# A change to a kernel

A Trainium2 kernel in Tile. Each change is traced through the code before it is run; then its result is given, and at the end why.

## The inputs

From the reference program:

~~~python
D_MODEL = 1024
BATCH = 1
SEQ = 256
DEPTH = 1
MEM_LEN = 256
EPS = 1e-6
S5_WIDTH = 512
S5_GROUP = 16
S5_GROUPS = S5_WIDTH // S5_GROUP
S5_STATE = 64
SGU_WIDTH = 1024
SGU_HEADS = 8
SGU_HEAD_DIM = SGU_WIDTH // SGU_HEADS
CHUNK = 128
XATTN_HEADS = 4
XATTN_HEAD_DIM = D_MODEL // XATTN_HEADS
D_FF = ((8 * D_MODEL // 3 + 255) // 256) * 256
OFF_U = S5_WIDTH
OFF_V = OFF_U + SGU_WIDTH
OFF_GA = OFF_V + SGU_WIDTH
OFF_GB = OFF_GA + D_MODEL
IN_COLS = OFF_GB + D_MODEL
DEPTH_2 = 2
GRID_W = 64
CTX_LEN = 256
HEAD_DIM = 64
BRANCH_WIDTH = D_MODEL // 2
FOURIER_GROUP_DIM = 64
FOURIER_GROUPS = BRANCH_WIDTH // FOURIER_GROUP_DIM
CONV_WIDTH = BRANCH_WIDTH
CONV_KERNEL = 31
GQA_Q_HEADS = BRANCH_WIDTH // HEAD_DIM
GQA_GROUP = 4
GQA_KV_HEADS = GQA_Q_HEADS // GQA_GROUP
DIFF_QK_DIM = HEAD_DIM
DIFF_V_DIM = 2 * HEAD_DIM
DIFF_HEADS = BRANCH_WIDTH // DIFF_V_DIM
N_BRANCH = 4
FFN_HIDDEN = -(-8 * D_MODEL // (3 * 256)) * 256
ROPE_BASE = 10000.0
Q_BLOCK = 128
LN_EPS = 1e-5
def setup_inputs(seed=0):
    out = dict(first_inputs(seed))
    for name, value in second_inputs(seed + 1).items():
        if name != "x":
            out[name + "_2"] = value
    return out
def setup_inputs(seed=0):
    import zlib
    import numpy as np
    out = dict(_drawn_inputs(seed))
    spreads = {}
    factors = {'mix_norm_g': 4.762,
     's5_lam_re': 8.0,
     's5_lam_im': 3.506,
     's5_log_step': 3.547,
     's5_b_re': 4.925,
     's5_b_im': 4.935,
     's5_c_re': 4.946,
     's5_c_im': 4.872,
     'sgu_ln_g': 8.0,
     'sgu_ln_b': 8.0,
     'sgu_bias': 7.574,
     'xattn_norm_g': 8.0,
     'mem_norm_g': 8.0,
     'ffn_norm_g': 3.892,
     'norm_mix_2': 8.0,
     'conv_b_2': 8.0,
     'conv_ln_g_2': 8.0,
     'conv_ln_b_2': 8.0,
     'q_norm_2': 8.0,
     'k_norm_2': 8.0,
     'lam_q1_2': 4.222,
     'lam_k1_2': 3.076,
     'lam_q2_2': 3.802,
     'lam_k2_2': 5.47,
     'diff_norm_2': 8.0,
     'norm_ffn_2': 6.851,
     'final_norm_2': 2.904}
    for name, (base, spread) in spreads.items():
        noise = np.random.default_rng([zlib.crc32(name.encode()), seed]).standard_normal(out[name].shape)
        drawn = base * np.exp(spread * noise) if base else spread * noise
        out[name] = __import__('jax').numpy.asarray(drawn.astype(out[name].dtype))
    for name, factor in factors.items():
        out[name] = (out[name] * factor).astype(out[name].dtype)
    return out
~~~

## The kernel

This version passes the check below. Parts that the changes do not touch are left out, as marked.

~~~python
import math
from contextlib import ExitStack
import numpy as np
import concourse.bass as bass
import concourse.tile as tile
from concourse import mybir
from concourse._compat import with_exitstack
F32 = mybir.dt.float32
F32R = mybir.dt.float32r
I32 = mybir.dt.int32
AF = mybir.ActivationFunctionType
ALU = mybir.AluOpType
ADD, SUB, MUL, MAX = ALU.add, ALU.subtract, ALU.mult, ALU.max
# ... lines 14 to 23 left out
WMAX = 1024
# ... lines 25 to 101 left out
def _prep(a):
# ... lines 103 to 133 left out
    for l in range(2):
# ... lines 135 to 142 left out
        o[f"ada{l}"] = np.ascontiguousarray(a["w_ada_2"][l].T)
# ... lines 144 to 150 left out
class Prog:
    def __init__(self, ctx, tc, t, voff, dbg):
        self.ctx, self.tc, self.nc, self.t, self.voff, self.dbg = ctx, tc, tc.nc, t, voff, dbg
        pool = lambda name, bufs, **k: ctx.enter_context(tc.tile_pool(name=name, bufs=bufs, **k))
# ... lines 155 to 162 left out
        self.due, self.mod, self.chain = 0, {}, None
# ... lines 164 to 171 left out
    def extra(self, es, pages):
        self.pxp = es.enter_context(self.tc.tile_pool(name="more", bufs=pages))
    def res(self, name, dt=F32):
        return self.rp.tile([128, PAGE], dt, tag="res", bufs=2, name=name)
# ... lines 176 to 179 left out
        return self.pgp.tile([128, PAGE], dt, tag="pg", name=name)
# ... lines 181 to 186 left out
    def t512(self, name, dt=F32, tag="n"):
        return self.tp.tile([128, 512], dt, tag=tag, bufs=self.NT[tag], name=name)
# ... lines 189 to 191 left out
    def ps(self, name, tag="pm"):
        return self.pp.tile([128, 512], F32, tag=tag, bufs=self.NP[tag], name=name)
# ... lines 194 to 203 left out
    def ts(self, out, a, s1, s2, op0, op1=None):
        if op1 is None:
# ... lines 206 to 211 left out
    def wload(self, src, kc, full=False):
        nc = self.nc
        n = src.shape[-1]
        if full:
            w = self.load(self.wp.tile([128, WMAX], F32, tag="wl", name="wf", bufs=3)[:, :n], src)
            return w.rearrange("p (k n) -> p k n", k=kc)
        raw = self.wp.tile([128, WMAX], F32, tag="wr", name="wr", bufs=3)[:, :n]
        nc.sync.dma_start(out=raw, in_=src)
        hi = self.wp.tile([128, WMAX], F32R, tag="wh", name="wh", bufs=3)[:, :n]
        lo = self.wp.tile([128, WMAX], F32R, tag="wl", name="wl", bufs=3)[:, :n]
        nc.scalar.copy(hi, raw)
        self.tt(lo, raw, hi.bitcast(F32), SUB)
# ... lines 224 to 233 left out
    def proj_fm(self, parts, rhs, n_tok, evac, blocks=None, tiles=None, groups=None, full=False, first=None):
        nt = parts[0][0].shape[3] // parts[0][1] // 128
        ks = [(p, b, k) for p, (src, kc) in enumerate(parts) for b in range(src.shape[1]) for k in range(kc)]
        whole = groups is None
        if whole:
            per = 512 // n_tok
            if tiles is None:
                tiles = [(c, j) for c in (range(parts[0][0].shape[0]) if blocks is None else blocks) for j in range(nt)]
            groups = [[(c, j, 0, n_tok) for c, j in tiles[i:i + per]] for i in range(0, len(tiles), per)]
        use = {}
        for gi, grp in enumerate(groups):
            for x in grp:
                use[x[0]] = gi
        w = {} if first is None else {(0, 0, 0): first}
        for gi, grp in enumerate(groups):
# ... lines 249 to 251 left out
            for jj, (c, j, _, _) in enumerate(grp):
                s = slice(j * 128, j * 128 + 128)
                for ki, (p, b, k) in enumerate(ks):
# ... lines 255 to 270 left out
    def proj_wide(self, parts, rhs, evac, blocks=None):
        nc = self.nc
        nt = parts[0][0].shape[3] // parts[0][1] // 128
        for c in range(parts[0][0].shape[0]) if blocks is None else blocks:
# ... lines 275 to 277 left out
            for j in range(nt):
# ... lines 279 to 281 left out
                for k, (h, l) in enumerate(ks):
# ... lines 283 to 306 left out
    def rsqrt(self, x, n, eps, chained=False):
# ... lines 308 to 314 left out
        for _ in range(3):
# ... lines 316 to 321 left out
    def ssq_add(self, st, hv, g=None):
# ... lines 323 to 325 left out
        def square(out):
            if g is None:
# ... lines 328 to 332 left out
        if w == 256:
            q = self.tp.tile([128, 256], F32, tag="q", bufs=2, name="q")
# ... lines 335 to 356 left out
    def means(self, st, parts):
        st["ps"] = st["share"]["ps"] if st["share"] else self.ps("ss", st["tag"])
        c = st["col"]
        for tt in range(2):
            for j, a in enumerate(parts):
# ... lines 362 to 366 left out
    def bcast_rows(self, cols, out=None):
        nc = self.nc
        if out is None:
# ... lines 370 to 374 left out
    def norm_apply(self, hk, rb, g, hi, lo, shift=None):
# ... lines 376 to 379 left out
        if shift is None:
# ... lines 381 to 385 left out
    def norm256(self, h, g, name, st, page=None, rb=None):
        if rb is None:
# ... lines 388 to 417 left out
    def sincos(self, x, n):
        tl = lambda nm: self.sp.tile([128, 64], F32, tag="sm", name=nm)[:, :n]
        k, r, u, s, c = tl("sk"), tl("sr"), tl("su"), tl("ss"), tl("sc")
# ... lines 421 to 436 left out
        for _ in range(2):
# ... lines 438 to 461 left out
    def s5_tables(self):
# ... lines 463 to 496 left out
        B = [s5.tile([128, 32, 16], F32, name=f"B{i}") for i in range(2)]
# ... lines 498 to 500 left out
        tmp = [self.t512("bt", F32, "e").rearrange("p (g c) -> p g c", g=32) for _ in range(4)]
        kb = [x.unsqueeze(2).broadcast_to([128, 32, 16]) for x in (kr, ki)]
        bb = [self.bc[i].rearrange("p (g c) -> p g c", g=32) for i in range(2)]
        self.cmul(B, bb, kb, tmp)
        wide = lambda nm: self.t512(nm, F32, "e")
        for (o0, a0, n, b0) in ((2, 1, 1, 1), (3, 1, 2, 2), (5, 1, 4, 4)):
            tmp = [wide("qt")[:, :n * 32].rearrange("p (k g) -> p k g", k=n) for _ in range(4)]
# ... lines 508 to 522 left out
        for _ in range(3):
# ... lines 524 to 537 left out
        for m in (1, 2, 4, 8, 16):
            bb = [x.unsqueeze(2).broadcast_to([128, 32, m]) for x in (ec, es)]
            A = [E[i][:, :, 0:m] for i in range(2)]
            tmp = [wide("rt")[:, :m * 32].rearrange("p (g k) -> p g k", k=m) for _ in range(4)]
            self.cmul([E[i][:, :, m:2 * m] for i in range(2)], A, bb, tmp)
# ... lines 543 to 552 left out
    def s5_F(self, gq):
        nc = self.nc
        F = [self.s5b.tile([128, 4, 9, 16], F32, tag="F", bufs=4, name=f"F{i}") for i in range(2)]
# ... lines 556 to 562 left out
        t1, t3 = [self.t512("ft", F32, "h").rearrange("p (g t c) -> p g t c", g=4, t=8) for _ in range(2)]
# ... lines 564 to 596 left out
    def s5_E(self, gq):
# ... lines 598 to 600 left out
        bb = [self.B[i][:, g].unsqueeze(2).broadcast_to(sh) for i in range(2)]
        pb = [self.PE[i][:, g].unsqueeze(3).broadcast_to(sh) for i in range(2)]
        v4 = lambda x: x.rearrange("p (g t c) -> p g t c", g=4, t=8)
        t1, t3 = [v4(self.s5b.tile([128, 512], F32, tag="et", name="et")) for _ in range(2)]
        E = [self.t512("E", F32, "e") for i in range(2)]
        self.tt(t1, bb[1], pb[1], MUL, nc.gpsimd)
        self.tt(t3, bb[1], pb[0], MUL, nc.gpsimd)
        self.tt(v4(E[0]), bb[0], pb[0], MUL)
        self.tt(v4(E[1]), bb[0], pb[1], MUL)
# ... lines 610 to 620 left out
    def s5_states(self, xa2):
# ... lines 622 to 646 left out
        for hf in range(2):
            V = self.pp.tile([128, 2, 512], F32, tag="sc", bufs=1, name="V")
# ... lines 649 to 667 left out
            if X is None:
# ... lines 669 to 687 left out
            for i, op in ((0, SUB), (1, ADD)):
                a, b = [v3(self.s5b.tile([128, 512], F32, tag="et", name="mt")) for _ in range(2)]
# ... lines 690 to 771 left out
        wh, wl = [x[:, 0] for x in self.wload(self.t["sgu_w"], 1)]
# ... lines 773 to 799 left out
    def first_mixer(self, h, x, room):
        nc, t = self.nc, self.t
        with ExitStack() as es:
            self.sp = es.enter_context(self.tc.tile_pool(name="small", bufs=16))
            self.s5 = es.enter_context(self.tc.tile_pool(name="s5", bufs=1))
            self.s5b = es.enter_context(self.tc.tile_pool(name="s5b", bufs=2))
            self.s5a = es.enter_context(self.tc.tile_pool(name="s5a", bufs=1))
# ... lines 807 to 825 left out
            rbs = self.tp.tile([128, 256], F32, tag="q", bufs=2, name="rbs")
# ... lines 827 to 873 left out
            _run(self.proj_fm([(t["w_xa"], 8)], full, 256, ev_xa, full=True, first=w0))
            self.bc = []
            bc = self.res("bc")
            for i, n in enumerate(("s5_bre", "s5_bim", "s5_cre", "s5_cim")):
# ... lines 878 to 883 left out
            _weave((st, 6, 18), (c, 1, 6))
            _weave((st, 1), (lags, 1, 6), (c, 1, 4))
            _weave((lags, 1), (c, 1, 8))
        room()
        _weave((out, 1, 9), (c, 1, 9))
        _run(out)
        _run(c)
    def first_merge(self, h, mn):
# ... lines 892 to 899 left out
        _run(self.proj_fm([(t["w_pa"], 4)], self.k256(self.ya), 256, ev_pa))
        mn = mn()
        st = self.stats()
        _run(self.proj_fm([(t["w_out"], 8)], self.k256((mh, ml)), 256, self.ev_add(h, 0.5, st), groups=self.tail(256)))
        return st, mn
    def ev_add(self, h, scale, st, also=None):
        def ev(n0, cnt, pv, t0=0):
# ... lines 907 to 909 left out
            if also is not None:
# ... lines 911 to 916 left out
    def xattn(self, h, st, mn, later):
# ... lines 918 to 929 left out
        _run(self.proj_fm([(t["w_k"], 8)], self.k256(mn), 256, ev_to(kp)))
        hn = self.norm256(h, self.v("xat_g"), "hx", st, rb=rb)
        lhs = lambda k, tt: tuple(mn[i][:, k * 256 + tt * 128:k * 256 + tt * 128 + 128] for i in range(2))
        _run(self.proj_tm(t["w_v"], 4, lhs, (0, 1), ev_v))
# ... lines 934 to 954 left out
        for i, _ in enumerate(self.proj_fm([(t["w_q"], 8)], self.k256(hn), 256, ev_to(qp))):
            self.fill(2)
            if i:
                next(hg)
        _run(hg)
        st = self.stats()
        _run(self.proj_fm([(t["w_xo"], 8)], self.k256(op), 256, self.ev_add(h, 1.0, st), groups=self.tail(256)))
        return st
    def scores(self, pair, nk, scale, turns=True):
        nc = self.nc
        ps = self.pp.tile([128, 2, 512], F32, tag="sc", bufs=1, name="sc")[:, :, :nk]
        n = len(pair[0][1])
        todo = [[(x, ps[:, x], q[i][a], k[i][b], i == a == b == 0, i == n - 1 and a == 1)
                 for i in range(n) for a, b in ((0, 0), (0, 1), (1, 0))] for x, (q, k) in enumerate(pair)]
# ... lines 969 to 973 left out
        es = [self.t512("e", F32, "e")[:, :nk] for _ in pair]
        for x, e in enumerate(es):
            nc.scalar.activation(e, ps[:, x], AF.Exp, bias=st[:, 2 + x:3 + x], scale=scale, accum_out=st[:, 4 + x:5 + x])
        nc.vector.reciprocal(st[:, 6:8], st[:, 4:6])
        return [(e, st[:, 6 + x:7 + x]) for x, e in enumerate(es)]
    def softmax(self, *args):
# ... lines 980 to 982 left out
        return [e for e, _ in out]
    def transposed(self, e, nkt, alloc):
# ... lines 985 to 987 left out
        for k0 in range(0, nkt, per):
            ps = self.ps("pT", "tr")
            for kk in range(per):
                for tt, x in enumerate(e):
# ... lines 992 to 997 left out
    def swiglu(self, gate, up, down, rhs, n_tok, pages, ev_down, thirds, lead=None, before_down=None):
# ... lines 999 to 1001 left out
        for ti, fs in enumerate(thirds):
# ... lines 1003 to 1006 left out
            def ev_g(n0, cnt, pv, t0=0, rb=None):
                if rb is not None:
# ... lines 1009 to 1015 left out
            def ev_u(n0, cnt, pv, t0=0, rb=None):
                v = gate_ps.pop((n0, t0))
                if rb is not None:
# ... lines 1019 to 1025 left out
            if ti == 0 and n_tok == 512:
                gu = [self.proj_fm([(w, 8)], rhs, n_tok, ev, groups=[[(0, 0, 0, 256)], [(0, 0, 256, 512)]])
                      for w, ev in ((gate, ev_g), (up, ev_u))]
                for _ in range(2):
                    for g in gu:
                        next(g)
                        yield
                _run(*gu)
                lo = 1
            for f in range(lo, len(fs), per):
                r, rb = lead if f == 0 and ti == 0 and lead else (rhs, None)
                blocks = fs[f:f + per]
                yield from self.proj_fm([(gate, 8)], r, n_tok, lambda *a: ev_g(*a, rb=rb), blocks=blocks)
                yield from self.proj_fm([(up, 8)], r, n_tok, lambda *a: ev_u(*a, rb=rb), blocks=blocks)
            r = lambda k: tuple(G[x][k // fpp][:, (k % fpp) * n_tok:(k % fpp + 1) * n_tok] for x in range(2))
            last = ti == len(thirds) - 1
            if last and before_down:
                before_down()
            yield from self.proj_fm(down(ti), r, n_tok, lambda *a: ev_down(ti, *a), groups=self.tail(n_tok) if last else None)
    def swiglu_wide(self, gate, up, down, rhs, page, ev_down, lead=None, before_down=None):
        nc = self.nc
        G = [page(i) for i in range(-(-NF // 4))]
        sums = {}
        def added(which, f, pv, rb):
            if f % 2 == 0:
                sums[which] = self.t512("sm", F32, "g")
            x = sums[which][:, f % 2 * 256:f % 2 * 256 + 256]
            nc.scalar.copy(x, pv[:, 1])
            self.tt(x, pv[:, 0], x, ADD)
            if rb is not None:
                self.tt(x, x, rb, MUL)
            return sums[which]
        def ev_g(f, pv, rb=None):
            x = added(0, f, pv, rb)
            if f % 2:
                th = self.t512("th", F32, "h")
                nc.scalar.activation(th, x, AF.Tanh, scale=0.5)
                self.stt(x, th, 1.0, x, ADD, MUL)
        def ev_u(f, pv, rb=None):
            x = added(1, f, pv, rb)
            if f % 2:
                self.tt(x, x, sums[0], MUL)
                g = G[f // 4].rearrange("p (f x n) -> p x f n", f=4, x=2)[:, :, f % 4 - 1:f % 4 + 1]
                self.split(x.rearrange("p (f n) -> p f n", f=2), g[:, 0], g[:, 1])
        for f in range(0, NF, 2):
            r, rb = lead if f == 0 and lead else (rhs, None)
            yield from self.proj_wide([(gate, 8)], r, lambda *a: ev_g(*a, rb=rb), [f, f + 1])
            yield from self.proj_wide([(up, 8)], r, lambda *a: ev_u(*a, rb=rb), [f, f + 1])
        if before_down:
            before_down()
        yield from self.proj_wide(down, lambda k: G[k // 4][:, k % 4 * 512:k % 4 * 512 + 512], ev_down)
    def hpair(self, name, page=None):
        x = [(page or self.page)(name, F32R) for _ in range(2)]
        at = lambda k: x[k // 4][:, k % 4 * 512:k % 4 * 512 + 512]
        return (lambda k: (at(k)[:, :256], at(k)[:, 256:])), at
    def ffn1(self, h, st, before_down):
        t = self.t
        g = self.v("ffn_g")
        nc = self.nc
        parts, raw = self.hpair("hr")
        for k in range(8):
            x, (hi, lo) = h[:, k * 256:k * 256 + 256], parts(k)
            nc.scalar.mul(hi, x, g[:, k:k + 1])
            self.stt(lo, x, g[:, k:k + 1], hi.bitcast(F32), MUL, SUB)
        rb = self.rs_bcast(st)
        parts, hn = self.hpair("hf")
        for k in range(8):
            self.norm_apply(h[:, k * 256:k * 256 + 256], rb, g[:, k:k + 1], *parts(k))
        self.hold()
        rbs = self.t512("rbs", F32, "n")[:, :256]
        nc.scalar.copy(rbs, rb)
        st = self.stats()
        st2 = self.stats(share=st)
        page = lambda i: (self.xpage if i < 4 else self.page)("G", F32R)
        self.run(self.swiglu_wide(t["w_gate"], t["w_up"], [(t["w_downa"], 8), (t["w_downb"], 6)], hn, page,
                                  self.ev_wide(h, 0.5, [(st, None), (st2, self.v("fin_g"))]), (raw, rbs), before_down), 0.25)
        return st
    def ev_wide(self, h, scale, sts):
        def ev(n, pv):
            s = slice(n * 256, n * 256 + 256)
            c = scale if isinstance(scale, float) else scale[:, n:n + 1]
            for x in range(2):
                self.stt(h[:, s], pv[:, x], c, h[:, s], MUL, ADD)
            if n % 2 or n >= 6:
                for st, g in sts:
# ... lines 1111 to 1120 stand in the diff
            self.due -= 1
            with self.tc.issue_after(self.chain) if self.chain else ExitStack():
                next(self.bg, None)
    def final(self, h, rb, g, out=None):
        for k in range(8):
            s = slice(k * 256, k * 256 + 256)
            self.stt(h[:, s], h[:, s], g[:, k:k + 1], rb, MUL, MUL)
            if out is not None and k % 2:
                s = slice((k - 1) * 256, (k + 1) * 256)
                self.nc.sync.dma_start(out=out[:, s], in_=h[:, s])
    def ada_pool(self, es):
        nc = self.nc
        self.ap = es.enter_context(self.tc.tile_pool(name="ada", bufs=1))
        self.sc = []
        for i in range(2):
            x = self.ap.tile([128, 1024], F32, name=f"silu{i}")
            nc.sync.dma_start(out=x, in_=self.t["c2"][i].partition_broadcast(128))
            for s in (slice(0, 512), slice(512, 1024)):
                th = self.ap.tile([128, 512], F32, tag="aj", bufs=1, name="aj")
                nc.scalar.activation(th, x[:, s], AF.Tanh, scale=0.5)
                self.stt(th, th, 1.0, x[:, s], ADD, MUL)
                self.ts(x[:, s], th, 0.5, None, MUL)
            self.sc.append(x)
    def ada(self, l, what, streams):
        nc = self.nc
        raw = [self.ap.tile([128, 2, 8], F32, tag="ar", bufs=4, name="ar") for _ in streams]
        for j in range(8):
            r = (what * 8 + j) * 128
            n = self.awn
# ... lines 1150 to 1160 stand in the diff
            self.tt(m, raw[i][:, 0], raw[i][:, 1], ADD)
            self.modulation(l, what, s, m, m)
    def ada_tiles(self, es, n, bufs):
        self.awn = n
        self.awp = es.enter_context(self.tc.tile_pool(name="adaw", bufs=bufs))
    def modulation(self, l, what, s, m, x):
        self.tt(m, x, self.v(f"bada{l}")[:, what * 8:what * 8 + 8], ADD)
        if what in (1, 4):
            g = self.v(f"nmix{l}" if what == 1 else f"nffn{l}")
            self.stt(m, m, 1.0, g, ADD, MUL)
        elif what in (2, 5):
            self.ts(m, m, 0.5, None, MUL)
        self.mod[l, what, s] = m
    def hpages(self, n_tok):
        kpp = PAGE // n_tok
        H = [[self.page("H", F32R) for _ in range(8 // kpp)] for _ in range(2)]
        return lambda k, a, b: tuple(H[x][k // kpp][:, (k % kpp) * n_tok + a:(k % kpp) * n_tok + b] for x in range(2))
    def norm_mod(self, l, what, i, h, rb, at, g=None):
        g = self.mod[l, what + 1, i] if g is None else g
        for k in range(8):
            hi, lo = at(k, i * 256, i * 256 + 256)
            self.norm_apply(h[:, k * 256:k * 256 + 256], rb, g[:, k:k + 1], hi, lo, self.mod[l, what, i][:, k:k + 1])
    def rope(self, x, n_x, out):
        nc = self.nc
        sw = self.ps("sw", "st")[:, :n_x]
        nc.tensor.matmul(sw, lhsT=self.swap, rhs=x[:, :n_x], start=True, stop=True)
        b = self.t512("rb", F32, "h")[:, :n_x]
        self.tt(b, sw, self.rot2[:, 256:512], MUL)
        self.tt(x[:, :n_x], x[:, :n_x], self.rot2[:, 0:256], MUL)
        self.tt(x[:, :n_x], x[:, :n_x], b, ADD)
        self.split(x, out[0], out[1])
    def head_norm(self, l, zs, gs, outs):
        nc = self.nc
        n = [z.shape[1] // 128 for z in zs]
        ps = self.ps("hs", "st")
        col = 0
        for z in zs:
            sq = self.t512("hq", F32, "h")[:, :z.shape[1]]
            nc.scalar.square(sq, z)
            for tt in range(z.shape[1] // 128):
                nc.tensor.matmul(ps[:, col:col + 2], lhsT=sq[:, tt * 128:tt * 128 + 128], rhs=self.bd64,
                                 start=True, stop=True)
                col += 2
        rs = self.rsqrt(ps[:, :col], col, EPS)
        col = 0
        for z, g, out in zip(zs, gs, outs):
            w = z.shape[1]
            rb = self.ps("hb", "tr")
            r = self.t512("hr", F32, "h")
            n = w // 64
            nc.vector.tensor_copy(r[:, :w].rearrange("p (j d) -> p j d", j=n), rs[:, col:col + n].unsqueeze(2).broadcast_to([128, n, 64]))
            for tt in range(w // 128):
                c = slice(tt * 128, tt * 128 + 128)
                nc.tensor.transpose(rb[:, c], r[:, c], self.ident)
                col += 2
            x = self.t512("hx", F32, "h")[:, :w]
            self.stt(x, z, g, rb[:, :w], MUL, MUL)
            self.rope(x, 256, out)
    def values(self, l, at, n):
        nc = self.nc
        vz = self.t512("vz", F32, "g")
        _run(self.proj_fm([(self.t[f"zv{l}"], 8)], lambda k: at(k, 0, 512), 512,
                          lambda n0, cnt, pv: nc.scalar.copy(vz, pv[:, 0]), blocks=[n]))
        ps = self.ps("vT", "tr")
        for tt in range(4):
            c = slice(tt * 128, tt * 128 + 128)
            nc.tensor.transpose(ps[:, c], vz[:, c], self.ident)
        v = [self.kvp.tile([128, 512], F32R, tag="v" + x, bufs=2, name="v" + x) for x in "hl"]
        self.split(ps, *v)
        return v
    def zproj(self, src, block, at, n, kind):
        nc = self.nc
        z = self.t512("z", F32, "g")
        hi, lo = [self.kvp.tile([128, 512], F32R, tag=kind + x, bufs=2, name=kind + x) for x in "hl"]
        _run(self.proj_fm([(src, 8)], lambda k: at(k, 0, n), n,
                          lambda n0, cnt, pv: nc.scalar.copy(z[:, :n], pv[:, 0]), blocks=[block]))
        return z[:, :n], (hi[:, :n], lo[:, :n])
    @staticmethod
    def halved(q, k, c, keys):
        half = lambda x, j, c: [tuple(y[64 * j:64 * j + 64, c] for y in x)]
# ... lines 1241 to 1244 left out
    def gqa(self, l, at, qs, branch):
        nc, t = self.nc, self.t
        nq = 256 * len(qs)
        kz, kp = self.zproj(t[f"zk{l}"], 0, at, 512, "k")
        self.head_norm(l, [kz], [self.v(f"kg{l}")], [kp])
        gv = self.values(l, at, 0)
        for n in range(4):
            z, q = self.zproj(t[f"zq{l}"], n, at, nq, "q")
            self.head_norm(l, [z], [self.v(f"qg{l}")], [q])
            yield
            for i in qs:
                keys = slice(0, 512) if i == 0 else slice(256, 512)
                nk = keys.stop - keys.start
                ops = self.ps("o", "o")
                ov = ops.rearrange("p (j n) -> p j n", j=2)
                es = [self.softmax(self.halved(q, kp, c, keys), nk, 0.125) for c in self.tts(i)]
                for j in range(2):
                    pt = self.transposed([e[j] for e in es], nk // 128, self.pt512)
                    for m in range(nk // 128):
                        kt = keys.start // 128 + m
                        self.mm3(ov[:, j], tuple(x[:, kt * 128:kt * 128 + 128] for x in gv),
                                 pt[m], m == 0, m == nk // 128 - 1)
                    yield
                c = slice(n * nq + i * 256, n * nq + i * 256 + 256)
                for j in range(2):
                    rows = slice(64 * j, 64 * j + 64)
                    self.split(ov[rows, j], branch[0][rows, c], branch[1][rows, c])
    def diff(self, l, at, qs, branch):
        nc, t = self.nc, self.t
        nq = 256 * len(qs)
        for n in range(4):
            zq, dq = self.zproj(t[f"zd{l}"], 2 * n, at, nq, "q")
            zk, dk = self.zproj(t[f"zd{l}"], 2 * n + 1, at, 512, "k")
            self.rope(zq, 256, dq)
            self.rope(zk, 256, dk)
            dv = self.values(l, at, 1 + n)
            yield
            for i in qs:
                keys = slice(0, 512) if i == 0 else slice(256, 512)
                nk = keys.stop - keys.start
                es = [self.scores(self.halved(dq, dk, c, keys), nk, 0.125) for c in self.tts(i)]
                for (e0, r0), (e1, r1) in es:
                    self.ts(e1, e1, r1, self.nlam[l], MUL, MUL)
                    self.stt(e0, e0, r0, e1, MUL, ADD)
                pt = self.transposed([e[0][0] for e in es], nk // 128, self.pt512)
                ops = self.ps("od", "o")[:, :256]
                for m in range(nk // 128):
                    kt = keys.start // 128 + m
                    self.mm3(ops, tuple(x[:, kt * 128:kt * 128 + 128] for x in dv),
                             pt[m], m == 0, m == nk // 128 - 1)
                o = self.t512("od", F32, "h")
                nc.scalar.copy(o[:, :256], ops)
                nc.scalar.square(o[:, 256:], ops)
                ps = self.ps("ds", "st")
                for tt in range(2):
                    nc.tensor.matmul(ps[:, tt:tt + 1], lhsT=o[:, 256 + tt * 128:384 + tt * 128], rhs=self.one128,
                                     start=True, stop=True)
                rs = self.rsqrt(ps[:, :2], 2, EPS)
                rb = self.bcast_rows(rs[:, :2])
                c = slice(n * nq + i * 256, n * nq + i * 256 + 256)
                x = self.t512("dx", F32, "h")[:, :256]
                self.stt(x, o[:, :256], self.dg[l], rb, MUL, MUL)
                self.split(x, branch[0][:, c], branch[1][:, c])
                yield
# ... lines 1309 to 1312 left out
    def fourier(self, qs, branch):
        nc, t, Z = self.nc, self.t, self.Z
        nq = 256 * len(qs)
# ... lines 1316 to 1319 left out
        for i in qs:
            for c0 in (0, 2):
# ... lines 1322 to 1337 left out
                self.split(o, *[x[:, :4 * nq].rearrange("p (c n) -> p c n", c=4)[:, c0:c0 + 2, i * 256:i * 256 + 256] for x in branch])
                yield
    def conv_in(self, l, at, qs):
        nc = self.nc
        nq = 256 * len(qs)
        ns = len(qs)
# ... lines 1344 to 1347 left out
        def ev(n0, cnt, pv):
# ... lines 1349 to 1358 left out
            th = self.t512("cth", F32, "g")[:, :nq].rearrange("p (s n) -> p s n", s=ns)
            nc.scalar.activation(th, g, AF.Tanh, scale=0.5)
            self.stt(uv, th, 1.0, a, ADD, MUL)
        yield from self.proj_fm([(self.t[f"zc{l}"], 8)], lambda k: at(k, 0, nq), nq, ev)
    def conv(self, l, qs, branch):
        nc = self.nc
        ns = len(qs)
        nq = 256 * ns
        cw = self.v(f"cw{l}")
        for c in range(4):
            u = self.U[:, c, 0:ns]
            y = self.cvp.tile([128, 512], F32, tag="cy", bufs=1, name="cy")[:, :nq].rearrange("p (s n) -> p s n", s=ns)
# ... lines 1371 to 1383 left out
        mb = ps[:, :nq]
        for c in range(4):
            nc.tensor.matmul(mb.rearrange("p (s n) -> p s n", s=ns), lhsT=self.one512.broadcast_to([128, 128]), rhs=yf(c), start=c == 0, stop=c == 3)
        acc = self.cvp.tile([128, 512], F32, tag="cy", bufs=1, name="cacc")[:, :nq]
        sv = lambda x: x.rearrange("p (s n) -> p s n", s=ns)
        for c in range(4):
            self.tt(yf(c), yf(c), sv(mb), SUB)
            if c == 0:
                nc.scalar.square(sv(acc), yf(c))
            else:
                q = self.t512("cq")[:, :nq]
                nc.scalar.square(sv(q), yf(c))
                self.tt(acc, acc, q, ADD)
        yield
        ps = self.ps("cv", "st")
        for tt in range(ntt):
            nc.tensor.matmul(ps[:, tt:tt + 1], lhsT=acc[:, tt * 128:tt * 128 + 128], rhs=self.one512, start=True, stop=True)
        rs = self.rsqrt(ps[:, :ntt], ntt, LN_EPS)
        rb = self.bcast_rows(rs)
        for c in range(4):
            self.stt(yf(c), yf(c), self.v(f"clg{l}")[:, c:c + 1], sv(rb), MUL, MUL)
            yield
        branch = self.oc = branch()
        for c in range(4):
            x, th = self.t512("cx")[:, :nq], self.t512("ct")[:, :nq]
            b, hb = self.v(f"clb{l}")[:, c:c + 1], self.hclb[l][:, c:c + 1]
            nc.scalar.activation(sv(th), yf(c), AF.Tanh, bias=hb, scale=0.5)
            nc.scalar.activation(sv(x), yf(c), AF.Identity, bias=b)
            self.stt(x, th, 1.0, x, ADD, MUL)
            s = slice(c * nq, c * nq + nq)
            nc.scalar.mul(branch[0][:, s], x, 0.5)
            self.stt(branch[1][:, s], x, 0.5, branch[0][:, s].bitcast(F32), MUL, SUB)
            yield
    def merge(self, l, b, at, nq, branch, M, first, last):
        nc, t = self.nc, self.t
        per = 512 // nq
        tpp = PAGE // nq
        gts = {}
        def ev_g(n0, cnt, pv):
            g = self.gtp.tile([128, 512], F32, tag="gt", name="gt")
            nc.scalar.activation(g, pv.rearrange("p j n -> p (j n)"), AF.Tanh, scale=0.5)
            gts[n0 % 8] = g
        def ev_b(n0, cnt, pv):
            m = M[0][n0 // tpp][:, (n0 % tpp) * nq:(n0 % tpp + cnt) * nq]
            g = gts.pop(n0)
            p = pv.rearrange("p j n -> p (j n)")
            if first:
                self.stt(m, g, 1.0, p, ADD, MUL)
                return
            self.stt(g, g, 1.0, p, ADD, MUL)
            if not last:
                self.tt(m, m, g, ADD)
            else:
                self.tt(g, m, g, ADD)
                if n0 % tpp == 0:
                    M[1].append((self.page("Mh", F32R), self.page("Ml", F32R)))
                self.split(g, *[x[:, (n0 % tpp) * nq:(n0 % tpp + cnt) * nq] for x in M[1][-1]])
        rb = lambda k: tuple(x[:, k * nq:k * nq + nq] for x in branch)
        for n in range(0, 8, per):
            blocks = list(range(b * 8 + n, b * 8 + n + per))
            yield from self.proj_fm([(t[f"zg{l}"], 8)], lambda k: at(k, 0, nq), nq, ev_g, blocks=blocks)
            yield from self.proj_fm([(t[f"wb{l}"][b], 4)], rb, nq, ev_b,
                                    tiles=[((n + j) // 2, (n + j) % 2) for j in range(per)])
    def mixer(self, l, hs, at, spill, then=None):
        nc, t = self.nc, self.t
        qs = [0] if l == 1 else [0, 1]
        nq = 256 * len(qs)
        with ExitStack() as es:
            new = lambda name, bufs: es.enter_context(self.tc.tile_pool(name=name, bufs=bufs))
            self.kvp, self.cvp, self.gtp, self.ptp = new("kv", 1), new("cv", 1), new("gt", 2), new("pt", 4)
            if l == 0:
                self.ada_tiles(es, 512, 1)
            br = lambda n: (self.page(n + "_hi", F32R), self.page(n + "_lo", F32R)) if nq == 512 else self.halves(n, F32R)
            brr = lambda n: (self.res(n + "_hi", F32R), self.res(n + "_lo", F32R))
            if l == 1:
                _run(self.conv_in(l, at, qs))
                self.Z = self.page("Zh", F32R), self.page("Zl", F32R)
            _run(self.fourier_in(l, at, (0, 1)))
            if l == 0:
                then()
                _run(self.conv_in(l, at, qs))
            of = brr("of")
            _run(self.fourier(qs, of))
# ... lines 1467 to 1480 stand in the diff
            rm = lambda k: tuple(x[:, (k % tpp) * nq:(k % tpp + 1) * nq] for x in M[1][k // tpp])
            sts = [self.stats(("st", "tr")[i]) for i in qs]
            _run(self.proj_fm([(t[f"wo{l}"], 8)], rm, nq, self.ev_res(l, 2, hs, qs, sts), groups=self.tail(nq)))
        return hs, sts
    def ffn2(self, l, hs, sts):
        t = self.t
        last = l == 1
        qs = [0] if last else [0, 1]
        if last:
            parts, both = self.hpair("H")
            self.norm_mod(l, 3, 0, hs[0], self.rs_bcast(sts[0]), lambda k, *_: parts(k))
            st = self.stats()
            _run(self.swiglu_wide(t[f"w1{l}"], t[f"w3{l}"], [(t[f"w2{l}a"], 8), (t[f"w2{l}b"], 6)], both,
                                  lambda i: self.page("G", F32R), self.ev_wide(hs[0], self.mod[l, 5, 0], [(st, None)])))
            return hs, [st]
        nq = 256 * len(qs)
        with ExitStack() as es:
            self.extra(es, 4)
            self.ada_tiles(es, 1024, 2)
            self.bg = _seq(self.ada(0, 5, [0, 1]), *[self.ada(1, x, [0, 1] if x < 2 else [0]) for x in range(6)])
            at = self.hpages(nq)
            for i in qs:
                rb = self.rs_bcast(sts[i])
                self.norm_mod(l, 3, i, hs[i], rb, at)
                self.hold()
            sts = [self.stats(("st", "tr")[i]) for i in qs]
            thirds = [list(range(8)), list(range(8, 16)), list(range(16, 22))]
            ev = self.ev_res(l, 5, hs, qs, sts)
            ev0 = self.ev_res(l, 5, hs, qs, None)
            pages = lambda ti, x, n: [(self.xpage if ti == 1 else self.page)("G", F32R) for i in range(n)]
            down = lambda ti: [(t[f"w2{l}a"][:, ti:ti + 1], 8)] if ti < 2 else [(t[f"w2{l}b"], 6)]
            self.run(self.swiglu(t[f"w1{l}"], t[f"w3{l}"], down, lambda k: at(k, 0, nq), nq, pages,
                                 lambda ti, *a: (ev if ti == len(thirds) - 1 else ev0)(*a), thirds), 0.8)
            _run(self.bg)
        return hs, sts
    def ev_res(self, l, what, hs, qs, sts):
        def ev(n0, cnt, pv, t0=0):
            for j in range(cnt):
                n = n0 + j
                s = slice(n * 256, n * 256 + 256)
                for x in range(pv.shape[2] // 256):
                    i = t0 // 256 + x
                    self.stt(hs[i][:, s], pv[:, j, x * 256:x * 256 + 256], self.mod[l, what, i][:, n:n + 1],
                             hs[i][:, s], MUL, ADD)
                    if sts is not None and (n % 2 or n >= 6):
                        self.ssq_add(sts[i], hs[i][:, (n if n >= 6 else n - 1) * 256:(n + 1) * 256])
        return ev
    def second_start(self):
        nc, t = self.nc, self.t
        ld = lambda n, w: self.cp.tile([128, w], F32, name=n)
        self.swap, self.rot2, self.bd64 = ld("swap", 128), ld("rope", 512), ld("bd64", 2)
        for n, x in (("swap", self.swap), ("rope", self.rot2), ("bd64", self.bd64)):
            nc.sync.dma_start(out=x, in_=t[n])
        self.one128, self.one512 = ld("one128", 1), ld("one512", 1)
        nc.vector.memset(self.one128, 1.0 / 128)
        nc.vector.memset(self.one512, 1.0 / 512)
        lam = self.t512("lam")
        nc.sync.dma_start(out=lam, in_=t["lam"][0].partition_broadcast(128))
        d = self.sp.tile([128, 64], F32, tag="sm", name="ld")[:, :4]
        for l in range(2):
            for j in range(2):
                o = l * 256 + j * 128
                junk = self.sp.tile([128, 64], F32, tag="sm", name="lj")
                nc.vector.scalar_tensor_tensor(junk, lam[:, o:o + 64], 1.0, lam[:, o + 64:o + 128], MUL, MUL,
                                               accum_out=d[:, 2 * l + j:2 * l + j + 1])
        e = self.cexp(d, 4)
        self.nlam, self.dg, self.hclb = [], [], []
        for l in range(2):
            li = 0.8 - 0.6 * math.exp(-0.3 * l)
            x, g, hb = ld(f"nlam{l}", 1), ld(f"dgs{l}", 1), ld(f"hclb{l}", 4)
            self.tt(x, e[:, 2 * l + 1:2 * l + 2], e[:, 2 * l:2 * l + 1], SUB)
            self.ts(x, x, -li, None, ADD)
            self.ts(g, self.v(f"dg{l}"), 1.0 - li, None, MUL)
            self.ts(hb, self.v(f"clb{l}"), 0.5, None, MUL)
            self.nlam.append(x)
            self.dg.append(g)
            self.hclb.append(hb)
def _run(*gens):
    for g in gens:
        for _ in g:
            pass
def _seq(*gens):
    for g in gens:
        yield from g
def _weave(*gens):
    _run(_woven(*gens))
def _woven(*gens):
    live = [[g, n, (m or [1 << 30])[0]] for g, n, *m in gens]
    while live:
        for x in list(live):
            for _ in range(x[1]):
                x[2] -= 1
                if x[2] < 0 or next(x[0], live) is live:
                    live.remove(x)
                    break
                yield
@with_exitstack
def kernel_body(ctx, tc, t, voff, out, dbg=None):
    p = Prog(ctx, tc, t, voff, dbg)
    flat = lambda x: x.rearrange("p k n -> p (k n)")
    h = p.res("hx")
    with ExitStack() as ea:
        with ExitStack() as es:
            mn = []
            def room():
                p.ada_pool(ea)
# ... lines 1587 to 1593 stand in the diff
            p.sp = es.enter_context(tc.tile_pool(name="small2", bufs=8))
            at = [None]
            hc = p.load(p.res("hc"), flat(t["ctx_2"]))
            rbc = p.sp.tile([128, 256], F32, name="rbc", bufs=1)
            tc.nc.scalar.copy(rbc, p.rs_bcast(p.ssq(hc, "tr")))
            st = p.xattn(h, st, mn, p.second_start)
            def context():
                _run(p.bg)
                at[0] = p.hpages(512)
                p.norm_mod(0, 0, 1, hc, rbc, at[0])
            st = p.ffn1(h, st, context)
            at = at[0]
            rs = p.rsqrt(st["ps"][:, :4], 4, EPS, True)
            g = p.tiny.tile([128, 40], F32, tag="tiny", name="g2")[:, :8]
            p.tt(g, p.mod[0, 1, 0], p.v("fin_g"), MUL)
            p.norm_mod(0, 0, 0, h, p.bcast_rows(rs[:, 2:4], st["ps"][:, 256:]), at, g)
            p.Z = p.page("Zh", F32R), p.page("Zl", F32R)
            _run(p.fourier_in(0, at, (2, 3)))
        HD = p.dr.tile([2, 128, PAGE], F32, name="HD")
        def first_out():
# ... lines 1614 to 1620 stand in the diff
    p.dump("l0c", hs[1])
    at = p.hpages(512)
    for i in range(2):
        p.norm_mod(1, 0, i, hs[i], p.rs_bcast(sts[i]), at)
    tc.nc.sync.dma_start(out=HD[1], in_=hs[0])
    hs, sts = p.mixer(1, hs, at, [HD[1]])
    hs, sts = p.ffn2(1, hs, sts)
    p.final(hs[0], p.rs_bcast(sts[0]), p.v("fin2_g"), out)
def kernel(**inputs):
    import concourse.bacc as _bacc
    from concourse.bass_utils import run_bass_kernel_spmd as _run_spmd
    arrays = _prep(inputs)
    voff, _ = _vec_layout(inputs)
    nc = _bacc.Bacc("TRN2", target_bir_lowering=False, num_devices=1)
    aps = {n: nc.dram_tensor(n, v.shape, mybir.dt.from_np(v.dtype), kind="ExternalInput").ap()
           for n, v in arrays.items()}
    out = nc.dram_tensor("out", (128, PAGE), F32, kind="ExternalOutput").ap()
    with tile.TileContext(nc) as tc:
        kernel_body(tc, aps, voff, out)
    r = _run_spmd(nc, [arrays], core_ids=[0])
    o = r.results[0]["out"]
    return np.ascontiguousarray(o.reshape(128, 8, T).transpose(2, 1, 0)).reshape(1, T, D)
~~~

## The check

Each version is built for the chip and then run in the instruction-level simulator with its race detector on. The run must end, and the outputs must be finite and agree with the reference within bounds. A version can fail by a data race, a semaphore race, a deadlock, NaN or inf, wrong values, a read of memory that it has not written, or a refusal by the build. The simulator fills memory that was never written with NaN and refuses most reads of bytes that still belong to an earlier tile. Tile gives a tile its slot at its first write; tiles of one tag take their slots in the order in which the code first writes them, while other ready work may be reordered; a deadlock over slots is found when the kernel is built.

## Change 1, to the kernel above

~~~diff
--- before.py
+++ after.py
@@ -1111,10 +1111,25 @@
                     self.ssq_add(st, h[:, (n if n >= 6 else n - 1) * 256:(n + 1) * 256], g)
         return ev
     def hold(self):
-        self.chain = [i for i in self.nc.cur_bb.bb.instructions if i.engine == mybir.EngineType.DVE][-1]
+        self.chain = self.newest()
+    def newest(self):
+        return next(i for i in reversed(self.nc.cur_bb.bb.instructions) if i.engine == mybir.EngineType.DVE)
+    def paced(self, gen, steps):
+        before = self.newest()
+        while True:
+            now = self.newest()
+            with self.tc.issue_after(before):
+                for _ in range(steps):
+                    if next(gen, gen) is gen:
+                        return
+            before = now
+            yield
     def run(self, gen, rate):
+        _run(self.filled(gen, rate))
+    def filled(self, gen, rate):
         for _ in gen:
             self.fill(rate)
+            yield
     def fill(self, rate):
         self.due += rate
         while self.due >= 1:
@@ -1150,11 +1165,15 @@
             for b in range(0, 1024, n):
                 w = self.awp.tile([128, n], F32, tag="aw", name="aw")
                 nc.sync.dma_start(out=w, in_=self.t[f"ada{l}"][r:r + 128, b:b + n])
-                for c in range(0, n, 512):
-                    for i, s in enumerate(streams):
-                        junk = self.ap.tile([128, 512], F32, tag="aj", bufs=1, name="aj")
-                        nc.vector.scalar_tensor_tensor(junk, w[:, c:c + 512], 1.0, self.sc[s][:, b + c:b + c + 512], MUL, MUL,
+                for i, s in enumerate(streams):
+                    m = n if i == len(streams) - 1 else 512
+                    for c in range(0, n, m):
+                        x = w[:, c:c + m]
+                        junk = x if m == n else self.ap.tile([128, 512], F32, tag="aj", bufs=1, name="aj")
+                        nc.vector.scalar_tensor_tensor(junk, x, 1.0, self.sc[s][:, b + c:b + c + m], MUL, MUL,
                                                        accum_out=raw[i][:, (b + c) // 512, j:j + 1])
+                    if m > 512:
+                        nc.vector.memset(raw[i][:, 1, j:j + 1], 0.0)
                 yield
         for i, s in enumerate(streams):
             m = self.cp.tile([128, 8], F32, name=f"mod{l}_{what}_{s}")
@@ -1467,14 +1486,15 @@
             M = [[self.page("M") for _ in range(nq // 256)]]
             og = br("og")
             cg = self.conv(l, qs, lambda: br("oc"))
-            _weave((self.gqa(l, at, qs, og), (3, 2)[l]), (self.merge(l, 0, at, nq, of, M, True, False), (1, 2)[l]), (cg, 8, 37))
+            _weave((self.gqa(l, at, qs, og), (3, 2)[l]), (self.merge(l, 0, at, nq, of, M, True, False), (1, 2)[l]),
+                   (self.paced(cg, 3), 1, 6))
+            od = brr("od")
+            _weave((self.diff(l, at, qs, od), (2, 2)[l]), (self.merge(l, 2, at, nq, og, M, False, False), (3, 3)[l]),
+                   (self.paced(cg, 3), 1, 5))
             self.hold()
-            od = brr("od")
-            _weave((self.diff(l, at, qs, od), (3, 4)[l]), (self.merge(l, 2, at, nq, og, M, False, False), (7, 6)[l]), (cg, 5, 5))
-            _run(cg)
-            self.run(self.merge(l, 1, at, nq, self.oc, M, False, False), 1.5)
+            _weave((self.filled(self.merge(l, 3, at, nq, od, M, False, False), 1.2), 1), (self.paced(cg, 2), 1))
             M.append([])
-            self.run(self.merge(l, 3, at, nq, od, M, False, True), 1)
+            self.run(self.merge(l, 1, at, nq, self.oc, M, False, True), 1.2)
             _run(self.bg)
             hs = [self.load(self.res(f"h{i}"), spill[i]) for i in qs]
             tpp = PAGE // nq
@@ -1587,7 +1607,7 @@
                 p.extra(es, 4)
                 p.ada_tiles(es, 1024, 2)
                 mn.append(p.memory())
-                p.bg = _seq(p.ada(0, 1, [0, 1]), p.ada(0, 0, [0, 1]))
+                p.bg = _seq(*[p.ada(0, x, [0, 1]) for x in (1, 0, 2)])
             p.first_mixer(h, flat(t["x"]), room)
             p.hold()
             st, mn = p.first_merge(h, mn[0])
@@ -1614,7 +1634,7 @@
             p.final(h, p.bcast_rows(rs[:, :2], p.ps("rb", "tr")), p.v("fin_g"))
             p.dump("first", h)
             tc.nc.sync.dma_start(out=HD[0], in_=h)
-        p.bg = _seq(p.ada(0, 2, [0, 1]), p.ada(0, 4, [0, 1]), p.ada(0, 3, [0, 1]))
+        p.bg = _seq(p.ada(0, 4, [0, 1]), p.ada(0, 3, [0, 1]))
         hs, sts = p.mixer(0, [h, hc], at, [HD[0], flat(t["ctx_2"])], first_out)
         hs, sts = p.ffn2(0, hs, sts)
     p.dump("l0x", hs[0])
~~~

### Trace

1. The hunks in order:
 - `hold`/`newest`/`paced`/`run`/`filled`: Python generators and issue edges on DVE; no buffer.
 - `ada`: operands of `scalar_tensor_tensor` over tile `aw` (pool `adaw`), junk tile `aj`, `raw` columns, one added memset.
 - `mixer`: weave counts, and merge order 0, 2, 3, 1 instead of 0, 2, 1, 3. This touches tag `pg` (at, M, og, oc, Mh, Ml), tag `res` (of, od), and tag `gt`.
 - `kernel_body`: `ada(0, 2)` moves from the mixer's queue to the first phase.

2. Pacing. `paced` calls `next(gen, gen) is gen`, so exhaustion returns cleanly, leaving the `with` block. In `_woven` the limit 6 allows six `next` calls, that is 18 conv steps. The second weave allows five, 15 more. The third has no limit, so conv is drained there. An abandoned `paced` is suspended at its `yield`, outside the `with`, so no edge scope stays open. Edges run from a newer DVE instruction to an older one, so by themselves they form no cycle. `self.oc` is evaluated in `self.run(self.merge(l, 1, at, nq, self.oc, ...))`, after the third weave has finished conv. The name exists by then.

3. `ada` with n = 1024 and streams [0, 1]. For i = 0, m = 512, and junk is `aj` at c = 0 and 512. For i = 1, m = 1024, and junk is `w` itself, written after both reads of stream 0. The accumulator goes to `raw[1][:, (0)//512, j]`, column 0, and `memset(raw[i][:, 1, j:j + 1], 0.0)` fills the other. The later `tt(m, raw[i][:, 0], raw[i][:, 1], ADD)` reads two written values. With one stream the same holds. This width closes.

4. `ada` with n = 512 (`self.ada_tiles(es, 512, 1)` in the layer-0 mixer). For i = 0, m = 512, c takes only 0, and `junk = x if m == n` tests 512 == 512. So stream 0 writes its product back into `w`. Does stream 1 still read the weights? It reads the same `x = w[:, 0:512]`, now w·silu0, and accumulates w·silu0·silu1. Tile orders the two accesses, so this is no race. The queue in that mixer is `p.ada(0, 4, [0, 1]), p.ada(0, 3, [0, 1])`, both with two streams and both drained by `_run(self.bg)` in the mixer. `mod[0, 4, 1]` and `mod[0, 3, 1]` are therefore wrong if the kernel builds. They modulate the context stream in `ffn2`, which layer 1 reads for keys and values.

5. Moved `ada(0, 2)`. It runs with n = 1024 and is drained by `_run(p.bg)` in `context`. `mod[0, 2, i]` is first read in `ev_res(l, 2, ...)` at the mixer's end. Written before read; closed.

6. Tag `res`, two slots. `od = brr("od")` follows `of`. `of` is read last by merge 0, in the first weave, so its slots can be freed. `od` is read by merge 3 and released before the `h0`, `h1` loads need the slots. Closed.

7. Tag `pg`, layer 0, nq = 512. PAGE is 2048 floats (the output is reshaped 128 x 8 x 256), 8 KiB per page, tpp = 4, per = 1. `at` is four pages, M[0] two, each branch pair two. In the old last merge the branch was `od`, in `res`. At n0 = 0 live pages were at 4 + M 2 + pair 2 = 8. At n0 = 4, after M[0][0] was last read at n0 = 3, they were at 4 + M[0][1] 1 + two pairs 4 = 9. The old code therefore needs at least nine slots.

8. The new last merge uses `self.oc`, which comes from `br("oc")`: pages at nq = 512. At n0 = 0: at 4 + oc 2 + M 2 + pair 2 = 10. At n0 = 4: at 4 + oc 2 + M[0][1] 1 + pairs 4 = 11. Can any be released earlier? The gate `at(k, 0, nq)` reads every k for every n up to 7, hence all four H pages. `rb` reads both oc pages for every n. The first Mh/Ml pair waits for `w_o`, which reads all of M[1]. M[0][1] is read for n0 = 4 to 7. None can be.

9. Can later work free them while the n0 = 4 split waits? The gate tile `g` of n = 4 is held until `self.split(g, ...)` writes Mh and Ml. `gt` has two slots. The gate for n = 5 can take the other, and the one for n = 6 cannot. So H is never released, oc is never released, and the split waits for a page. With ten or fewer slots this is a cycle.

10. How many slots can there be? The pool's count is in a left-out line, so a bound is formed from what coexists in the layer-0 mixer, per partition.
 - `res` 2 x 8192 = 16384; `wr`, `wh`, `wl` 9 x 4096 = 36864.
 - `kv` 6 tags x 2 x 2048 = 24576; `gt` 4096; `cy` 2048.
 - `silu` 8192, `aj` 2048, `aw` 2048.
 - `pt`: four 512-wide tiles, if that is what `pt512` gives, 8192.
 - Conv data for four channels of 512 tokens, at least 8192.
 - `t512`: e at least 4 (`es` of two pairs), h at least 2 (`x` and `b`), g at least 2 (`zq`, `zk`), n at least 2 (`cx`, `ct`): ten x 2048 = 20480; `q` 2048.
 
 Sum: 135168 bytes, 132 KiB, before constants. The Trainium skill's SBUF page puts usable space at about 208 KiB. That leaves 76 KiB, nine pages and 4 KiB for constants. Eleven pages would make 220 KiB. The old minimum of nine fits exactly; eleven does not.

11. Could the earlier weaves already block? At, M, og and oc make 10 pages. With nine, an oc page waits for og, which merge 2 releases at its end. Conv's DVE edges point only to older instructions, and the merge does not depend on oc, so that one resolves. The last merge has no such way out.

12. Operands: in-place `scalar_tensor_tensor` over 1024 floats has both SBUF inputs starting at partition 0. The added memset is on DVE, as is the accumulator, into a disjoint column. Legal and ordered.

13. Weighing. Two faults stand. The ada overwrite at n = 512 is certain in the printed lines and would give wrong values, but only once the kernel builds and runs. The page demand of 11 against a pool bounded to about nine closes a slot cycle at n0 = 4 of the layer-0 last merge, and slot deadlocks are found at the build, so it is met first. The remaining doubt is the unseen pool count. The forecast is a deadlock over page slots, with wrong values as the runner-up.

Verdict before the run: it deadlocks (chance of passing: 3 in 100).

### Result

The version deadlocked.

~~~text
DeadlockException: Deadlock detected!
Tile Mh_10867 (needed by I-10869, InstTensorCopy from kernel.py::210) is waiting for a slot of tag 'pg' of pool 'pages' (bufs=8); all of that tag's slots are held by H_5609, H_5610, H_5611, H_5612, M_6950, M_6951, oc_hi_10360, oc_lo_10361.
Tile gt_10970 (needed by I-10971, InstActivation from kernel.py::1443) is waiting for a slot of tag 'gt' (without tag= or offset=, a tile's tag is its name) of pool 'gt' (bufs=2); all of that tag's slots are held by gt_10840, gt_10906.
Tile pp_11044 (needed by I-11051, InstMatmult from kernel.py::231) is waiting for a slot of tag 'pm' of pool 'psum' (bufs=3); all of that tag's slots are held by pp_10939, pp_10980, pp_11007.
Tile wh_11144 (needed by I-11146, InstTensorCopy from kernel.py::222) is waiting for a slot of tag 'wh' (without tag= or offset=, a tile's tag is its name) of pool 'wts' (bufs=3); all of that tag's slots are held by wh_11047, wh_11074, wh_11111.
Tile wr_11241 (needed by I-11242, InstDMACopy from kernel.py::219) is waiting for a slot of tag 'wr' (without tag= or offset=, a tile's tag is its name) of pool 'wts' (bufs=3); all of that tag's slots are held by wr_11142, wr_11179, wr_11208.
If the tiles on a line above must be live at the same time, raise bufs= for their tag or give some of them another tag.
  line 1658, in kernel: with tile.TileContext(nc) as tc:
~~~

## Trying a fix

Steps 8 and 9 found it, already at n0 = 0: four H, two M and oc_hi, oc_lo hold all 8 `pg` slots, Mh_10867 waits, gt_10840 and gt_10906 stay held. The last merge's branch must sit in `res`, so oc moves there. Step 4's overwrite is mended too.

~~~diff
--- before.py
+++ after.py
@@ -1170,5 +1170,5 @@
                     for c in range(0, n, m):
                         x = w[:, c:c + m]
-                        junk = x if m == n else self.ap.tile([128, 512], F32, tag="aj", bufs=1, name="aj")
+                        junk = x if i == len(streams) - 1 else self.ap.tile([128, 512], F32, tag="aj", bufs=1, name="aj")
                         nc.vector.scalar_tensor_tensor(junk, x, 1.0, self.sc[s][:, b + c:b + c + m], MUL, MUL,
                                                        accum_out=raw[i][:, (b + c) // 512, j:j + 1])
@@ -1486,5 +1486,5 @@
             M = [[self.page("M") for _ in range(nq // 256)]]
             og = br("og")
-            cg = self.conv(l, qs, lambda: br("oc"))
+            cg = self.conv(l, qs, lambda: brr("oc"))
             _weave((self.gqa(l, at, qs, og), (3, 2)[l]), (self.merge(l, 0, at, nq, of, M, True, False), (1, 2)[l]),
                    (self.paced(cg, 3), 1, 6))
~~~

The last merge starts with six pages, as in the passing kernel, and can take Mh and Ml. The new risk is tag `res`: oc waits until merge 3 has released od. Merge 3 needs nothing that conv's tail holds, so this wait should end, provided that conv reaches `branch()` after od's first write, which the left-out step count makes likely. Only the last stream now overwrites `w`. No space is added. Chance of passing: 82 in 100.

The patched version passed the check.

The run confirms that with oc in `res` and `w` kept for the last stream the check passes; it was not run on a chip, and neither hunk was tested alone. The patch cures the fault. It gives up overlap: oc now waits until merge 3 releases od. "must sit in `res`" is too strict: running merge 1 before a final merge 3 would let oc stay in `pg`, and ten `pg` slots, if they fit, would also let the first pair open. The try credits step 9 with n0 = 0, which only step 8 counted. When conv reaches `branch()` was guessed from left-out lines.

## Why change 1 failed

A tile holds its slot until its last reader has run, as the message shows. Only the last merge opens Mh and Ml pages, while H, both M pages and its own branch still have readers. Before the change that merge read od, which `brr` places in tag `res`, so two `pg` slots were free when the first pair was opened. A merge on `br("oc")` at `nq` 512 has none free, and the gates that would finish with H stand behind the blocked split.

On a chip. The build stops while the instructions are being ordered, so no program exists and nothing reaches a chip.

The trace in hindsight. Step 8 decided it with "At n0 = 0: at 4 + oc 2 + M 2 + pair 2 = 10", but steps 9 and 13 put the block at n0 = 4. Both M pages are still held, so it is n0 = 0.

Step 7, "needs at least nine slots", is false: eight suffice. Step 9, "So H is never released", is false for n0 = 4, since gate matmuls need a `pm` slot, not a `gt` slot: the three `pm` tiles likely take gate 6, branch 6 and gate 7, after which H is fully read. Step 8's "None can be" fails there likewise for H. Step 9's "With ten or fewer slots this is a cycle" falls with it: ten slots cover n0 = 0, so the cycle needs nine slots or fewer and closes at n0 = 0.

Step 10 guessed at left-out pools and allowed nine pages; the message gives 8. Step 11's "With nine" inherits that. Step 10's "The old minimum of nine" and step 13's "page demand of 11" are false with steps 7 and 9: the old order needs eight slots, and the new one ten.

The result settles the page count. Step 4's overwrite of `w` at n = 512 stands by the code, but no run showed it; the patched version does not have it.

To carry over. When merge stages are reordered, recount the page tag at each output allocation of the stage that opens new pages, the first one included, including which pool its input branch lives in. Before calling a peak above the slot count a deadlock, follow how far the readers of the held tiles can still run on the slots of the other tags that they need, here those of PSUM.
